# A change to a kernel

A Trainium2 kernel in raw Bass. Each change is traced through the code before it is run; then its result is given, and at the end why.

## The inputs

From the reference program:

~~~python
D_MODEL = 1024
BATCH = 1
SEQ = 2048
DEPTH = 1
CHUNK = 64
N_MEM = 256
ROPE_THETA = 10000.0
EPS = 1e-6
NEG = -1e30
SWA_HEADS = 8
SWA_KV_HEADS = 2
SWA_GROUP = SWA_HEADS // SWA_KV_HEADS
SWA_HEAD_DIM = 64
SWA_WINDOW = 128
SWA_WIN_CHUNKS = SWA_WINDOW // CHUNK
MLA_HEADS = 4
MLA_Q_RANK = 192
MLA_KV_RANK = 128
MLA_NOPE_DIM = 64
MLA_ROPE_DIM = 32
MLA_QK_DIM = MLA_NOPE_DIM + MLA_ROPE_DIM
MLA_V_DIM = 64
MLA_QBLOCK = 128
MEM_HEADS = 4
MEM_HEAD_DIM = 64
COL_SWA_Q = SWA_HEADS * SWA_HEAD_DIM
COL_SWA_K = SWA_KV_HEADS * SWA_HEAD_DIM
COL_SWA_V = SWA_KV_HEADS * SWA_HEAD_DIM
COL_MLA_Q = MLA_Q_RANK
COL_MLA_KV = MLA_KV_RANK
COL_MLA_KR = MLA_ROPE_DIM
COL_MEM_Q = MEM_HEADS * MEM_HEAD_DIM
COL_SIZES = (COL_SWA_Q, COL_SWA_K, COL_SWA_V, COL_MLA_Q, COL_MLA_KV, COL_MLA_KR, COL_MEM_Q)
D_IN = sum(COL_SIZES)
SPLIT_POINTS = tuple(int(v) for v in np.cumsum(COL_SIZES)[:-1])
D_FF = 4 * D_MODEL
kernel_name = "hybrid_swa_mla_memxattn_block"
def setup_inputs(seed: int = 0) -> dict:
    key = jax.random.key(seed)
    ks = jax.random.split(key, 24)
    f32 = jnp.float32
    def w(k, shape, fan_in):
        return jax.random.normal(k, shape, f32) * (fan_in ** -0.5)
    def gain(k, shape):
        return 1.0 + 0.02 * jax.random.normal(k, shape, f32)
    L = DEPTH
    return {
        "x": jax.random.normal(ks[0], (BATCH, SEQ, D_MODEL), f32),
        "mem": jax.random.normal(ks[1], (BATCH, N_MEM, D_MODEL), f32),
        "g_attn": gain(ks[2], (L, D_MODEL)),
        "w_in": w(ks[3], (L, D_MODEL, D_IN), D_MODEL),
        "swa_q_norm": gain(ks[4], (L, SWA_HEAD_DIM)),
        "swa_k_norm": gain(ks[5], (L, SWA_HEAD_DIM)),
        "swa_sinks": 0.5 * jax.random.normal(ks[6], (L, SWA_HEADS), f32),
        "mla_q_a_norm": gain(ks[7], (L, MLA_Q_RANK)),
        "mla_w_uq": w(ks[8], (L, MLA_Q_RANK, MLA_HEADS * MLA_QK_DIM), MLA_Q_RANK),
        "mla_kv_a_norm": gain(ks[9], (L, MLA_KV_RANK)),
        "mla_w_ukv": w(ks[10], (L, MLA_KV_RANK, MLA_HEADS * (MLA_NOPE_DIM + MLA_V_DIM)), MLA_KV_RANK),
        "mla_q_norm": gain(ks[11], (L, MLA_QK_DIM)),
        "mla_k_norm": gain(ks[12], (L, MLA_QK_DIM)),
        "mem_norm": gain(ks[13], (L, D_MODEL)),
        "mem_w_kv": w(ks[14], (L, D_MODEL, 2 * MEM_HEADS * MEM_HEAD_DIM), D_MODEL),
        "mem_q_norm": gain(ks[15], (L, MEM_HEAD_DIM)),
        "mem_k_norm": gain(ks[16], (L, MEM_HEAD_DIM)),
        "w_o": w(ks[17], (L, MIX_WIDTH, D_MODEL), MIX_WIDTH),
        "g_ffn": gain(ks[18], (L, D_MODEL)),
        "w_ff1": w(ks[19], (L, D_MODEL, D_FF), D_MODEL),
        "w_ff2": w(ks[20], (L, D_FF, D_MODEL), D_FF),
    }
def setup_inputs(seed=0):
    import zlib
    import numpy as np
    out = dict(_drawn_inputs(seed))
    spreads = {}
    factors = {'g_attn': 8.0,
     'swa_q_norm': 8.0,
     'swa_k_norm': 8.0,
     'swa_sinks': 8.0,
     'mla_q_a_norm': 8.0,
     'mla_kv_a_norm': 8.0,
     'mla_q_norm': 8.0,
     'mla_k_norm': 8.0,
     'mem_norm': 8.0,
     'mem_q_norm': 8.0,
     'mem_k_norm': 8.0,
     'g_ffn': 9.482}
    for name, (base, spread) in spreads.items():
        noise = np.random.default_rng([zlib.crc32(name.encode()), seed]).standard_normal(out[name].shape)
        drawn = base * np.exp(spread * noise) if base else spread * noise
        out[name] = __import__('jax').numpy.asarray(drawn.astype(out[name].dtype))
    for name, factor in factors.items():
        out[name] = (out[name] * factor).astype(out[name].dtype)
    return out
~~~

## The kernel

This version passes the check below. Parts that the changes do not touch are left out, as marked.

~~~python
from contextlib import ExitStack
import numpy as np
import concourse.bass as bass
from concourse import mybir
ALU = mybir.AluOpType
ACT = mybir.ActivationFunctionType
AX = mybir.AxisListType
F32 = mybir.dt.float32
F32R = mybir.dt.float32r
P = 128
SEQ, DM, FF = 2048, 1024, 4096
NMEM = 256
KD = DM // P
NT = SEQ // P
# ... lines 15 to 17 left out
SH, SKV, SD = 8, 2, 64
# ... lines 19 to 21 left out
MH, MD = 4, 64
# ... lines 23 to 30 left out
HP = SH // 2
# ... lines 32 to 54 left out
def wait(eng, sem, value, alone=True):
    if not isinstance(value, int) or value > 0:
        eng.wait_ge(sem, value)
    if alone and not isinstance(value, int) and eng.engine in ALONE:
        eng.sem_inc(ALONE[eng.engine], 1)
# ... lines 60 to 77 left out
def products(pe, out, parts, st=None, first=True, last=True):
    n = len(parts) * 3
    j = 0
    for l_hi, l_lo, r_hi, r_lo in parts:
        for a, b in ((l_hi, r_hi), (l_hi, r_lo), (l_lo, r_hi)):
            ins = pe.matmul(out, a, b, start=(first and j == 0), stop=(last and j == n - 1))
            j += 1
    if st is not None:
        st.add(ins)
    return ins
# ... lines 88 to 93 left out
CW = 512
RQ, RL = 5, 3
KP, KR, VR = 3, 3, 4
# ... lines 97 to 151 left out
def early_visits(nc, ctx, A, S, R, x_at):
# ... lines 153 to 158 left out
    KB, HC = 1024, DM // 2
# ... lines 160 to 167 left out
    w_hi_done, w_lo_done = sem("w_hi_done"), sem("w_lo_done")
# ... lines 169 to 219 left out
    def half(pe, bank, v, a):
# ... lines 221 to 224 left out
        for k in range(HP):
            ins = products(pe, bank, [(m_hi[v % 2][:, k, :], m_lo[v % 2][:, k, :], w_hi[:, k, cols], w_lo[:, k, cols])],
                           first=k == 0, last=k == HP - 1)
        ins.then_inc(y_made, 1)
    def add(dve, bank, v, a):
        dve.wait_ge(y_made, 2 * v + a + 1)
        dve.wait_ge(x_loaded[v], 16)
        part = x2[v][:, a * HC:(a + 1) * HC]
# ... lines 233 to 240 left out
def opening(nc, c, sb, sem, ident, A, S, W, x, x_loaded, at, xT_hi1, xT_lo1, banks):
# ... lines 242 to 245 left out
    KB = 1024
# ... lines 247 to 256 left out
    g_mem, g_col, k_gain = sb("g_mem", [P, KD]), sb("g_col", [P, KD]), sb("k_gain", [P, 2, MD])
    stat = [sb(f"m_stat{b}", [P, 8]) for b in range(NMT)]
    half, junk = sb("m_half", [P, 8]), at["junk"]
# ... lines 260 to 264 left out
    w_hi_done, w_lo_done = sem("mem_w_hi_done"), sem("mem_w_lo_done")
    rows_turned, mT_hi_done, mT_lo_done = sem("mem_rows_turned"), sem("mem_T_hi_done"), sem("mem_T_lo_done")
    squared, averaged, rms = sem("mem_squared"), sem("mem_averaged"), sem("mem_rms")
    made, kept, k_squared, k_summed = sem("mem_made"), sem("mem_kept"), sem("mem_k_squared"), sem("mem_k_summed")
# ... lines 269 to 345 left out
    def vector(dve):
# ... lines 347 to 349 left out
        for k in range(KD):
            dve.wait_ge(w_hi_done, k + 1)
            dve.scalar_tensor_tensor(out=w_lo[:, k, :], in0=w_raw[:, k, :], scalar=g_mem[:, k:k + 1],
                                     in1=w_hi[:, k, :].bitcast(F32), op0=ALU.mult, op1=ALU.subtract).then_inc(w_lo_done, 1)
# ... lines 354 to 390 left out
    def tensor_products(pe):
        for b in range(NMT):
            pe.wait_ge(mT_lo_done, b + 1)
            for k in range(KD):
                if b == 0:
                    pe.wait_ge(w_lo_done, k + 1)
                ins = products(pe, pM[b], [(mT_hi[b][:, k, :], mT_lo[b][:, k, :], w_hi[:, k, :], w_lo[:, k, :])],
                               first=k == 0, last=k == KD - 1)
            ins.then_inc(made, 1)
# ... lines 400 to 415 left out
def front(nc, ctx, ident, A, S, W, R, X, E):
# ... lines 417 to 425 left out
    with ExitStack() as c:
        def sb(name, shape, dt=F32):
            return c.enter_context(nc.sbuf_tensor("p_" + name, shape, dt))
        def ps(name, shape):
            return c.enter_context(nc.psum_tensor("p_" + name, shape, F32))
# ... lines 431 to 445 left out
        turned = sb("turned", [P, SH + SKV, SD])
# ... lines 447 to 540 left out
        def first(t):
# ... lines 542 to 549 left out
        with nc.Block() as block:
            @block.sync
            def _(sp):
# ... lines 553 to 595 left out
                def store_l(t, hi, lo):
                    for j, dst in enumerate((S["q_mla"], S["k_mla"])):
                        wait(sp, l_hi_done, t.n * 2 + 1 + j)
                        sp.dma_start(dst[0].rearrange("c p t -> p c t")[:, :, span(t)], hi[j][:, :, :].bitcast(F32)).then_inc(l_stored[j], 16)
                        wait(sp, l_lo_done, t.n * 2 + 1 + j)
                        sp.dma_start(dst[1].rearrange("c p t -> p c t")[:, :, span(t)], lo[j][:, :, :].bitcast(F32)).then_inc(l_stored[j], 16)
                def drain(ta, tb, tc):
                    sp.wait_ge(projected, NT * B_PE)
                    sp.wait_ge(m_stored, 32 * QT)
                    for done in l_stored:
                        sp.wait_ge(done, 32 * QT)
# ... lines 607 to 779 left out
            def _(ac):
                ac.preload_act_table(ACT.Exp)
                O["scalar"](ac)
                def prepare():
                    O["scalar_keys"](ac)
                    wait(ac, sink_loaded, 16)
                    for n in range(2):
                        for e in range(2):
                            half = slice(e * CHUNK, (e + 1) * CHUNK)
                            ac.activation(sink[half, n * HP:(n + 1) * HP], sink_raw[half, :].rearrange("p (k e) -> p k e", e=2)[:, :, e],
                                          ACT.Copy, scale=1.0 / SCALE).then_inc(sink_made, 1)
                    wait(ac, up_loaded, 16 * 3)
                    wait(ac, g_up_loaded, 16 * 3)
                    for k, (r, w) in enumerate(UP):
                        ac.activation(up_his[k][0:r, :], up_raw[k][0:r, :], ACT.Copy, scale=g_up[0:r, k:k + 1]).then_inc(up_hi, 1)
# ... lines 795 to 828 left out
                def scale_latents(t, turn):
# ... lines 830 to 832 left out
                    st.add(ac.activation(lat[:, 0:2, :].rearrange("p a q -> p (a q)")[:, 0:LQR], proj[:, C_QA:C_KVA], ACT.Copy,
                                         scale=stat[:, 14:15]))
# ... lines 835 to 846 left out
                def exponent(t):
                    wait(ac, w_dve, t.n * W_DVE + 4)
                    ac.activation(prob[:, :, 0:KEYS + 1], prob[:, :, 0:KEYS + 1], ACT.Exp, scale=SCALE).then_inc(exp_done, 1)
# ... lines 850 to 991 left out
            def _(dve):
# ... lines 993 to 1093 left out
                def latent_low(t, j, src, hi, lo):
                    wait(dve, l_hi_done, t.n * 2 + 1 + j)
                    dve.tensor_tensor(lo[j][:, :, :], src[:, 0:LC * P].rearrange("p (c q) -> p c q", q=P),
                                      hi[j][:, :, :].bitcast(F32), ALU.subtract).then_inc(l_lo_done, 1)
# ... lines 1098 to 1217 left out
            def _(pe):
                def cut(t, j, inside=None):
# ... lines 1220 to 1223 left out
                    for k in range(KD):
# ... lines 1225 to 1228 left out
                        ins = products(pe, pP[(t.b + j) % 2][:, 0:z - a],
                                       [(xT_hi[t.b][:, k, :], xT_lo[t.b][:, k, :], W["in_hi"][:, k, a:z], W["in_lo"][:, k, a:z])],
                                       first=k == 0, last=k == KD - 1)
                    ins.then_inc(projected, 1)
                def up(t, j):
                    k, e = j // 3, j % 3
                    hi, lo = (uq_hi[:, k, :], uq_lo[:, k, :]) if k < 2 else (ukv_hi[:, :], ukv_lo[:, :])
# ... lines 1236 to 1409 left out
    def last_stores(sp):
        rows, b = slice((NT - 1) * P, NT * P), (NT - 1) % 2
        for j, dst in enumerate((S["q_mla"], S["k_mla"])):
            for e, part in enumerate((last_hi, last_lo)):
                sp.dma_start(dst[e].rearrange("c p t -> p c t")[:, :, rows], part[j][:, :, :].bitcast(F32)).then_inc(l_stored[j], 16)
# ... lines 1415 to 1417 left out
ROWS_BLK = 512
HD = DM // 2
HF = FF // 2
KH = KD // 2
UNITS = HF // P
NOPS = 7
P1, P6, P5, P2, P7, P4, P3 = range(NOPS)
def load_w1(eng, F, n, par, c):
    for i in range(2):
        eng.dma_start(F["w1_raw"][par][:, i, :, :], F["w1_view"][:, :, bass.ds(c * P + i * HF, P)]).then_inc(F["w1_loaded"][par], 16)
# ... lines 1428 to 1435 left out
def mlp(nc, ctx, F, A, S, out, bank):
# ... lines 1437 to 1439 left out
    base = F["base"]
    def at(name, shape, off, dt=F32):
        return nc.alloc_sbuf_tensor_at(f"f_{name}", shape, dt, offset=base + off)
    def sem(name):
        return ctx.enter_context(nc.semaphore(f"f_{name}"))
    KB = 1024
    HI, LO, SLOT, SUMS, TMP = (124 * KB, 140 * KB, 116 * KB), (132 * KB, 148 * KB, 156 * KB), 80 * KB, (108 * KB, 172 * KB), 164 * KB
    KEEP = [[178, 180, 182, 184, 202, 204, 114], [188, 190, 192, 194, 196, 198, 200]]
    t_hi = F["t_hi"] + [at(f"t_hi{j}", [P, KH, ROWS_BLK], HI[j - 4], F32R) for j in range(4, NOPS)]
    t_lo = F["t_lo"] + [at(f"t_lo{j}", [P, KH, ROWS_BLK], LO[j - 4], F32R) for j in range(4, NOPS)]
    t_raw = F["t_raw"] + [at(f"t_raw{j}", [P, KH, ROWS_BLK], LO[j - 4]) for j in range(4, NOPS)]
    w1_hi = [at(f"w1_hi{j}", [P, KH, P], SLOT + 4 * KB * j, F32R) for j in range(NOPS)]
    w1_lo = [at(f"w1_lo{j}", [P, KH, P], SLOT + 4 * KB * j + 2 * KB, F32R) for j in range(NOPS)]
    w1_raw, w1_loaded = F["w1_raw"], F["w1_loaded"]
# ... lines 1454 to 1468 left out
    r3 = [at(f"r3{k}", [P, HD], r3_at[k]) for k in range(KT)]
    r1 = [at(f"r1{k}", [P, HD], places[k]) for k in range(KT)]
    r4 = [at(f"r4{k}", [P, HD], places[KT + k]) for k in range(KT)]
    tmp = [at(f"tmp{b}", [P, HD], TMP + 4 * KB + 2 * KB * b) for b in range(2)]
# ... lines 1473 to 1479 stand in the diff
    c11_read, c22_read, c21_read, c12_read = sem("c11_read"), sem("c22_read"), sem("c21_read"), sem("c12_read")
    a11_made, a22_made, a12_made, a21_made = sem("a11_made"), sem("a22_made"), sem("a12_made"), sem("a21_made")
    a11_relued, a22_relued = sem("a11_relued"), sem("a22_relued")
    a_summed = sem("a_summed")
# ... lines 1484 to 1494 left out
    read_of = {P1: p1_kept, P6: u2_made, P5: c22_read, P2: c11_read, P7: u3_made, P4: c21_read, P3: c12_read}
# ... lines 1496 to 1504 left out
    def is_unit(u, n):
        return isinstance(u.n, int) and u.n == n
    def left(u, j):
        raw, sums = w1_raw[u.par], w1_sum[u.par]
        return {P1: raw[:, 0, 0:KH, :], P2: raw[:, 0, KH:, :], P4: raw[:, 1, KH:, :], P7: raw[:, 1, 0:KH, :],
                P5: sums[:, 0, :, :], P6: sums[:, 1, :, :], P3: sums[:, 2, :, :]}[j]
    STEPS = NOPS * KT
    Q1, Q2, Q6, Q7, Q4, Q5, Q3 = range(NOPS)
# ... lines 1513 to 1535 left out
    def load_t(sp, p, j):
        wait(sp, made[j], UNITS * p)
        sp.dma_start(t_raw[j][:, :, :], S["hop"][p, j]).then_inc(t_loaded[j], 16)
    def sum_w1(pool, u, half):
        raw, sums = w1_raw[u.par], w1_sum[u.par]
        a11_, a12_, a21_, a22_ = raw[:, 0, 0:KH, :], raw[:, 0, KH:, :], raw[:, 1, 0:KH, :], raw[:, 1, KH:, :]
        if half == 0:
            wait(pool, w1_loaded[u.par], 32 * (u.pair + 1))
            wait(pool, w_lo_done, split_count(unit_at(0, 0, 0), P3) if is_unit(u, 2) else NOPS * (u.n - 1))
# ... lines 1545 to 1551 left out
    def split_count(u, j):
        if is_unit(u, 0) and j in (P4, P3):
            return j + 2
        if is_unit(u, 1) and j == P1:
            return P7 + 2
        return NOPS * u.n + j + 1
    def split_w1_hi(ac, u, j):
        wait(ac, w1_loaded[u.par], 32 * (u.pair + 1))
        if j in (P5, P6, P7, P3):
            wait(ac, w_summed, 4 * u.n + {P5: 1, P6: 2, P7: 3, P3: 4}[j])
        wait(ac, made[j], u.n)
        ac.activation(w1_hi[j][:, :, :], left(u, j), ACT.Copy).then_inc(w_hi_done, 1)
    def split_w1_lo(dve, u, j):
        wait(dve, w_hi_done, split_count(u, j))
        dve.tensor_tensor(w1_lo[j][:, :, :], left(u, j), w1_hi[j][:, :, :].bitcast(F32), ALU.subtract).then_inc(w_lo_done, 1)
    def keep_p1(ac, u):
        wait(ac, made[P1], u.n + 1)
        wait(ac, c11_read, u.n)
# ... lines 1570 to 1579 stand in the diff
        wait(sp, w_summed, 4)
        load_w1(sp, F, 2, 0, 2)
        T["last_sums"](sp)
        def store(u, ks=range(NOPS)):
            of_unit = ((a11, a11_made, u.n + 1), (a12, a12_made, u.n + 1), (s2, a_summed, 4 * u.n + 2),
                       (a21, a_summed, 4 * u.n + 3), (a22, a22_made, u.n + 1), (s1, a_summed, 4 * u.n + 1),
                       (s4, a_summed, 4 * u.n + 4))
            for k in ks:
                x, done, count = of_unit[k]
                wait(sp, done, count)
                cols = slice(u.p * ROWS_BLK, (u.p + 1) * ROWS_BLK)
                sp.dma_start(S["aop"][k, bass.ds(u.c, 1), :, cols].rearrange("a p t -> (a p) t"), x[u.par][:, :]).then_inc(stored[u.par], 16)
        def load_right(n):
            if n == 0:
                wait(sp, made[P3], N1)
# ... lines 1595 to 1597 left out
        def load_step(s):
            q, k = s // KT, s % KT
            if s < AR:
                wait(sp, made[s // 2], N1)
            else:
                wait_used(sp, s - AR)
            if q == 0:
                wait(sp, stored[k % 2], 16 * NOPS * ((UNITS + k) // 2 + 1))
            sp.dma_start(a_raw[s % AR][:, :], S["aop"][q, k]).then_inc(a_loaded[s % AR], 16)
            if s < WRG:
                wait(sp, w_lo_done, NOPS * N1)
# ... lines 1609 to 1628 left out
        def body(at):
# ... lines 1630 to 1645 left out
            if later is not None:
                wait(sp, w_lo_done, NOPS * (later.n - 2) + 6)
# ... lines 1648 to 1660 left out
    def gpsimd(pool):
        def sum_a(u):
# ... lines 1663 to 1665 left out
            wait(pool, stored[b], 16 * NOPS * u.pair)
# ... lines 1667 to 1684 left out
        def body(at):
            if is_unit(at(0), 1):
                T["turned_left"](pool)
            if is_unit(at(0), UNITS):
                wait(pool, t_lo_done, 2 * NOPS)
# ... lines 1690 to 1707 left out
    def scalar(ac):
        def split_t(p, j):
            wait(ac, t_loaded[j], 16 * (p + 1))
            ac.activation(t_hi[j][:, :, :], t_raw[j][:, :, :], ACT.Copy).then_inc(t_hi_done, 1)
        def square(a, u, read, relued, done):
# ... lines 1713 to 1716 left out
            ac.activation(x, x, ACT.Square).then_inc(done, 1)
# ... lines 1718 to 1729 left out
        first = unit_at(0, 0, 0)
        for j in range(4, NOPS):
            if j == P4:
                split_w1_hi(ac, unit_at(0, 0, 1), P1)
# ... lines 1734 to 1744 stand in the diff
            if is_unit(u, UNITS):
                split_w1_hi(ac, v, P1)
                split_t(1, P4)
                split_t(1, P3)
            if v is not None:
                if not is_unit(u, UNITS) and not is_unit(u, 0):
# ... lines 1751 to 1755 left out
            if is_unit(u, N1 - 1):
# ... lines 1757 to 1762 left out
            if is_unit(u, N1 - 1):
# ... lines 1764 to 1770 left out
            if v is not None:
                split_w1_hi(ac, v, P4)
                if turns:
                    split_t(1, P2)
                split_w1_hi(ac, v, P3)
# ... lines 1776 to 1780 left out
                for b in range(8):
                    wait(ac, y_made, b + 1)
                    ac.activation(y2[:, b, :], banks2[b][:, :], ACT.Copy).then_inc(y_read, 1)
            split_step(s)
# ... lines 1785 to 1791 stand in the diff
            dve.scalar_tensor_tensor(out=x, in0=x, scalar=0.0, in1=x, op0=ALU.max, op1=ALU.mult).then_inc(done, 1)
        def split_step(s):
            q, k = s // KT, s % KT
            w, a = s % WRG, s % AR
# ... lines 1796 to 1819 left out
                    ins = dve.tensor_tensor(xs(q, b), src, xs(q, b), ALU.add)
                    if q == Q5:
                        ins.then_inc(c22_added, 1)
                        ins = dve.tensor_tensor(y2[:, b, :], src, y2[:, b, :], ALU.add)
                ins.then_inc(y_read, 1)
# ... lines 1825 to 1831 stand in the diff
            split_w1_lo(dve, first, j)
            if j != P7:
                split_t(0, j)
        def body(at):
            u, v = at(0), at(1)
            turns = is_unit(u, UNITS - 1)
            if is_unit(u, 1):
                T["turned_left"](dve)
            if is_unit(u, UNITS):
                split_w1_lo(dve, v, P1)
                split_t(1, P4)
            elif v is not None and not is_unit(u, 0):
                split_w1_lo(dve, v, P1)
            wait(dve, made[P6], u.n + 1)
# ... lines 1846 to 1848 left out
            dve.tensor_tensor(u2[:, :], bank[P6][:, :], p1[:, :], ALU.add).then_inc(u2_made, 1)
            if v is not None:
# ... lines 1851 to 1853 left out
                if is_unit(u, UNITS):
                    split_t(1, P3)
            wait(dve, made[P5], u.n + 1)
            wait(dve, u2_made, u.n + 1)
            wait(dve, c12_read, u.n)
            dve.tensor_tensor(u4[:, :], bank[P5][:, :], u2[:, :], ALU.add).then_inc(u4_made, 1)
            if is_unit(u, N1 - 1):
# ... lines 1861 to 1863 left out
            wait(dve, made[P2], u.n + 1)
            wait(dve, stored[u.par], 16 * NOPS * u.pair)
            dve.tensor_tensor(a11[u.par][:, :], bank[P2][:, :], p1[:, :], ALU.add).then_inc(c11_read, 1)
            if is_unit(u, N1 - 1):
# ... lines 1868 to 1872 left out
            wait(dve, made[P7], u.n + 1)
            wait(dve, c21_read, u.n)
            wait(dve, c22_read, u.n)
            dve.tensor_tensor(u3[:, :], bank[P7][:, :], u2[:, :], ALU.add).then_inc(u3_made, 1)
            wait(dve, u3_made, u.n + 1)
            dve.tensor_tensor(a22[u.par][:, :], bank[P5][:, :], u3[:, :], ALU.add).then_inc(c22_read, 1)
# ... lines 1879 to 1882 left out
            wait(dve, made[P4], u.n + 1)
            dve.tensor_tensor(a12[u.par][:, :], bank[P4][:, :], u3[:, :], ALU.add).then_inc(c21_read, 1)
            square(a12, u, c21_read, a12_made)
            if v is not None:
                split_w1_lo(dve, v, P4)
                if turns:
                    split_t(1, P2)
            wait(dve, made[P3], u.n + 1)
            wait(dve, u4_made, u.n + 1)
            dve.tensor_tensor(a21[u.par][:, :], bank[P3][:, :], u4[:, :], ALU.add).then_inc(c12_read, 1)
            square(a21, u, c12_read, a21_made)
            if v is not None:
                split_w1_lo(dve, v, P3)
# ... lines 1896 to 1906 left out
    def tensor(pe):
        def body(at):
            u, v = at(0), at(1)
            for j in (P6, P5, P2, P7):
                if is_unit(u, 0):
                    if j < 4:
                        continue
                    T["bank_left"](pe, j)
                product(pe, u, j)
            if v is not None:
                product(pe, v, P1)
            product(pe, u, P4)
            if is_unit(u, 0):
                T["bank_left"](pe, P3)
            product(pe, u, P3)
        each(pe, body)
        for q in range(NOPS):
            for g in range(KT // 2):
                s = KT * q + 2 * g
                wait(pe, w2_lo_done, s + 2)
                wait(pe, a_lo_done, s + 2)
                for b in range(8):
                    if q == 0 and g == 0:
                        if b:
                            wait(pe, read_of[(None, P1, P6, P2, P7, P5, P4, P3)[b]], N1)
                    elif g == 0:
                        wait(pe, y_read, 8 * (q - 1) + b + 1)
                    tok = slice(b * P, (b + 1) * P)
                    ins = products(pe, banks2[b][:, :], [(a_hi[x % AR][:, tok], a_lo[x % AR][:, tok], w2_hi[x % WRG][:, :], w2_lo[x % WRG][:, :])
                                                         for x in (s, s + 1)], first=g == 0, last=g == KT // 2 - 1)
# ... lines 1937 to 1940 left out
    T.update(sync=sync, gpsimd=gpsimd, scalar=scalar, vector=vector, tensor=tensor)
    return T
def attend_and_project(nc, ctx, ident, F, A, S, R, E, banks, M):
# ... lines 1944 to 1948 left out
    HC = DM // 2
    RX, RW = 4, 3
    TB = 32
    def cols(u):
        return slice(u * UQ, (u + 1) * UQ)
# ... lines 1954 to 1974 left out
    N, NUNITS = len(steps), len(units)
# ... lines 1976 to 2000 left out
    for U, x in enumerate(units):
        first, last = chunk_slot[x["chunks"][0]], chunk_slot[x["chunks"][-1]]
# ... lines 2003 to 2009 left out
        if U % 4 == 3:
            last = U + 1 == NUNITS
# ... lines 2012 to 2027 left out
    RAMP = -6
    visits, portion_slot = [], []
    LOCAL_OF = (range(NE, 8), range(8, 11), range(11, 13), range(13, NT), ())
    for u in range(NU + 1):
        local = [(t, 0) for t in LOCAL_OF[u]]
        other = [(t, 1) for t in range(QT * u - QT, QT * u)] if u else []
        if u == NU:
            first = ready[u - 1]
# ... lines 2036 to 2039 left out
        lo, n = first_slot[u] if u else RAMP, 2 * (len(local) + len(other))
        hi = first_slot[u + 1]
# ... lines 2042 to 2068 left out
    for v, (t, part) in enumerate(visits):
        first, half, last = (portion_slot[v * 2 * KH + i] for i in (0, KH - 1, 2 * KH - 1))
# ... lines 2071 to 2116 left out
        for part, s in enumerate(lows):
# ... lines 2118 to 2120 left out
    for half in range(2):
# ... lines 2122 to 2138 left out
    KB = 1024
# ... lines 2140 to 2145 left out
    def sem(name):
        return ctx.enter_context(nc.semaphore(f"a_{name}"))
# ... lines 2148 to 2170 left out
    hT = [sb(f"hT{b}", [P, KD, P], at=(192 + 4 * b) * KB) for b in range(2)]
    wo_raw = [sb(f"wo_raw{b}", [P, DM], at=(192 + 4 * b) * KB) for b in range(RW)]
    tsum = sb("tsum", [P, 3, KH, P], at=200 * KB)
    g_col = sb("g_col", [P, KD], at=206 * KB)
    half_ = sb("half", [P, 1], at=206 * KB + 64)
# ... lines 2176 to 2189 left out
    w_hi_done, w_lo_done, g_loaded = sem("w_hi_done"), sem("w_lo_done"), sem("g_loaded")
# ... lines 2191 to 2194 left out
    turned, kept, summed = sem("turned"), sem("kept"), sem("summed")
    x2_stored = [sem(f"x2_stored{b}") for b in range(RX)]
    h_stored = [sem(f"h_stored{b}") for b in range(2)]
# ... lines 2198 to 2214 left out
    def turned_bank(t, e):
        return pO[1][:, :].rearrange("p (k q) -> p k q", q=P) if e and t >= NT - QT else pX
# ... lines 2217 to 2219 left out
    def store_sums(sp, t, half):
# ... lines 2221 to 2223 left out
        for k in (2 * half, 2 * half + 1):
            j, src = sums[k]
            sp.wait_ge(summed, t // 2 * 4 + k + 1)
            sp.dma_start(S["hop"][a, j, :, :, rows], src).then_inc(h_stored[1] if j == P5 else t_stored, 16)
    def last_sums(sp):
        for half in range(2):
            store_sums(sp, NT - 1, half)
    def all_turned(eng):
        eng.wait_ge(h_stored[0], 32 * NT // 2)
        eng.wait_ge(h_stored[1], 32 * NT // 2)
        eng.wait_ge(t_stored, 48 * NT // 2)
    def all_rows(sp):
# ... lines 2236 to 2238 left out
    def sync(sp):
        rest = min(min(at[x]) for x in ("kp_load", "q_load", "ql_load", "k_load", "v_load"))
        for s in slots:
            if s == rest:
                for done in (*R["front_l_stored"], R["front_m_stored"]):
                    sp.wait_ge(done, 32 * NT)
# ... lines 2245 to 2267 left out
            for n in of("v_load", s):
                U, j, w = pieces[n]
                hd, b, T = units[U]["hd"], n % VR, CW // P
                sp.wait_ge(pv_done, piece_last[n - VR] + 1)
                sp.dma_start(vals[:, b, 0:w // P, :, :].bitcast(F32).rearrange("p t e d -> p (t e d)"),
                             S[hd["v"]][:, hd["h"], j * T:j * T + w // P, :, :].rearrange("p t e d -> p (t e d)")).then_inc(v_loaded[b], 16)
            for k in of("wo_load", s):
                wait(sp, w_lo_done, k + 1 - RW)
# ... lines 2276 to 2282 left out
            for v in of("x_load", s):
                t, part = visits[v]
# ... lines 2285 to 2295 left out
                if v == 0:
                    R["last_stores"](sp)
                    with nc.allow_non_contiguous_dma(reason="one gain per feature"):
                        sp.dma_start(g_col[:, :], A["g_ffn"][0].rearrange("(k p) -> p k", p=P)).then_inc(g_loaded, 16)
            for v in of("x2_store", s):
                t, part = visits[v]
                sp.wait_ge(added, 2 * v + 2)
                sp.dma_start(S["x2" if part else "x_local"][t * P:(t + 1) * P, :], x2[v % RX][:, :]).then_inc(x2_stored[v % RX], 16)
            for t in of("h_store", s):
                a, r, e = t // 8, t % 8 // 2, t % 2
                rows = slice(r * P, (r + 1) * P)
                sp.wait_ge(kept, 2 * t + 2)
                if not e:
                    sp.dma_start(S["hop"][a, P1, :, :, rows], hT[0][:, 0:KH, :]).then_inc(h_stored[0], 16)
                    sp.dma_start(S["hop"][a, P2, :, :, rows], hT[0][:, KH:, :]).then_inc(h_stored[0], 16)
                else:
                    sp.dma_start(S["hop"][a, P3, :, :, rows], hT[1][:, KH:, :]).then_inc(h_stored[1], 16)
            for t, half in of("t_store", s):
                store_sums(sp, t, half)
            for j in of("t_load", s):
                sp.wait_ge(pv_done, N)
                sp.wait_ge(h_stored[0], 32 * NT // 4)
                sp.wait_ge(h_stored[1], 32 * NT // 4)
                sp.wait_ge(t_stored, 48 * NT // 4)
                sp.dma_start(F["t_raw"][j][:, :, :], S["hop"][0, j]).then_inc(F["t_loaded"][j], 16)
# ... lines 2321 to 2327 left out
    def gpsimd(pool):
# ... lines 2329 to 2344 left out
        for s in slots:
# ... lines 2346 to 2364 left out
            for t, half in of("t_sum", s):
                own, prev, done = hT[1], hT[0], t // 2 * 4
                if half == 0:
                    pool.wait_ge(kept, 2 * t + 2)
                    if t == NT - 1:
                        pool.wait_ge(F["t_lo_done"], NOPS)
                    wait(pool, t_stored, 48 * (t // 2))
                    pool.tensor_tensor(tsum[:, 0, :, :], own[:, KH:, :], own[:, 0:KH, :], ALU.subtract).then_inc(summed, 1)
                    wait(pool, summed, done + 1)
                    pool.tensor_tensor(own[:, 0:KH, :], own[:, 0:KH, :], prev[:, 0:KH, :], ALU.subtract).then_inc(summed, 1)
                else:
                    pool.tensor_tensor(tsum[:, 1, :, :], tsum[:, 0, :, :], prev[:, 0:KH, :], ALU.add).then_inc(summed, 1)
                    wait(pool, summed, done + 3)
                    pool.tensor_tensor(tsum[:, 2, :, :], prev[:, KH:, :], tsum[:, 1, :, :], ALU.subtract).then_inc(summed, 1)
            for n, half in of("w_sum", s):
# ... lines 2380 to 2383 left out
                if n == 1:
                    pool.wait_ge(y_made, 2 * NV)
                    pool.wait_ge(F["t_lo_done"], 5)
                M["sum_w1"](pool, unit_at(0, 0, n), half)
    def scalar(ac):
        ac.preload_act_table(ACT.Exp)
        for s in slots:
            if 0 <= s < N:
# ... lines 2392 to 2394 left out
                scale = float(units[U]["hd"]["D"]) ** -0.5
# ... lines 2396 to 2399 left out
                if d0 >= 0:
                    ac.activation(dst[CHUNK:, d0:d0 + CHUNK], zeros[CHUNK:, 0:CHUNK], ACT.Copy)
                    ac.activation(dst[0:CHUNK, d0:], src[0:CHUNK, d0:], ACT.Exp, scale=scale)
                    ac.activation(dst[CHUNK:, d0 + CHUNK:], src[CHUNK:, d0 + CHUNK:], ACT.Exp, scale=scale).then_inc(exp_done, 1)
                else:
                    ac.activation(dst[:, :], src[:, :], ACT.Exp, scale=scale).then_inc(exp_done, 1)
                if on_act[s]:
                    wait(ac, pv_done, s + 1 - RP)
                    ac.activation(p_hi[s % RP][:, :], src[:, :], ACT.Exp, scale=scale).then_inc(hi_act, 1)
            for U in of("turn", s):
                ac.wait_ge(row_turned, U + 1)
                ac.wait_ge(q_loaded[U % RQ], 16 * (U // RQ + 1))
                D = units[U]["hd"]["D"]
# ... lines 2413 to 2432 left out
            for v, ks in of("m_split", s):
                t, part = visits[v]
# ... lines 2435 to 2445 left out
            for t in of("square", s):
# ... lines 2447 to 2449 left out
                wait(ac, turned, 2 * t)
# ... lines 2451 to 2453 left out
            for t in of("norm", s):
                ac.wait_ge(squared, t + 1)
                ac.wait_ge(rms, 2 * t + 2)
                ac.activation(xn[:, :], x2[visit_of[t, 1] % RX][:, :], ACT.Copy, scale=stat[:, 2:3]).then_inc(normed, 1)
            for j in of("t_high", s):
                ac.wait_ge(F["t_loaded"][j], 16)
                ac.activation(F["t_hi"][j][:, :, :], F["t_raw"][j][:, :, :], ACT.Copy).then_inc(F["t_hi_done"], 1)
# ... lines 2461 to 2467 left out
    def take_h(dve, t, e):
        dve.wait_ge(turned, 2 * t + e + 1)
        if e == 0:
            wait(dve, g_loaded, 16)
            dve.wait_ge(w_lo_done, KH)
            wait(dve, summed, 4 * (t // 2))
# ... lines 2474 to 2482 stand in the diff
            src = pA[n % 2]
            dve.wait_ge(scored, n + 1)
            if n == units[U]["chunks"][0]:
                wait(dve, reduced, U)
# ... lines 2487 to 2491 left out
        def negate(U):
            last = units[U]["chunks"][-1]
            dve.wait_ge(max_done, last + 1)
# ... lines 2495 to 2497 left out
            dve.tensor_reduce(neg_max[:, :, 0], part_max[:, :, 0 if units[U]["hd"]["causal"] else 1:chunks[last][2] + 2], AX.X, ALU.max, negate=True
# ... lines 2499 to 2507 left out
        def scale(g, i):
            part = mixed[g // 2 % 2][:, (2 if i == 0 else 0) + g % 2, :]
            dve.wait_ge(spread, 2 * g + i + 1)
            dve.tensor_tensor(part, part, spread_bank(g, i), ALU.mult).then_inc(scaled, 1)
        def split_wo(k):
            dve.wait_ge(w_hi_done, k + 1)
            dve.tensor_tensor(w_lo[:, k, :], wo_raw[k % RW][:, :], w_hi[:, k, :].bitcast(F32), ALU.subtract).then_inc(w_lo_done, 1)
        def split_m(v, ks):
            t, part = visits[v]
            raw = some(mixed[t // QT % 2], ks)[:, :, t % QT * P:(t % QT + 1) * P] if part else swa[t % 2][:, :, :]
# ... lines 2518 to 2526 left out
        for s in slots:
# ... lines 2528 to 2533 left out
            for g, i in of("scale", s):
                if g < LAST:
                    scale(g, i)
# ... lines 2537 to 2558 left out
            for g, i in of("scale", s):
                if g == LAST:
                    scale(g, i)
            for v, ks in of("m_split", s):
                if v >= NV - QT:
                    split_m(v, ks)
            for v, a in of("added", s):
                if v >= NV - QT:
# ... lines 2567 to 2580 stand in the diff
        def chunk_scores(n):
            U, q, ch, w = chunks[n]
            b = chunk_piece[n] % KP
            pe.wait_ge(q_loaded[U % RQ], 16 * (U // RQ + 1))
            pe.wait_ge(kp_loaded[b], 16 * (chunk_piece[n] // KP + 1))
# ... lines 2586 to 2589 left out
        for s in slots:
            for n in of("chunk", s)[0::2]:
                chunk_scores(n)
            if 0 <= s < N:
# ... lines 2594 to 2603 left out
                keys = slice(k % (CW // P) * P, (k % (CW // P) + 1) * P)
# ... lines 2605 to 2617 left out
            if 0 <= r < N:
# ... lines 2619 to 2626 left out
                products(pe, pO[U % 2][0:VW, c0:], [(vt[:, 0, :], vt[:, 1, :], p_hi[r % RP][:, c0:], p_lo[r % RP][:, c0:])],
                         first=(k == 0), last=(r + 1 == end_of(U))).then_inc(pv_done, 1)
            for v, a, k in of("portion", s):
                b, part = m_of(v), visits[v][1]
# ... lines 2631 to 2642 left out
                if part and v == visit_of[0, 1]:
                    pe.wait_ge(w_lo_done, k + 1)
                ins = products(pe, y_bank(v, a)[:, :], [(m_hi[b][:, k, :], m_lo[b][:, k, :], high[:, k, cols_o], low[:, k, cols_o])],
                               first=(k == 0), last=(k == KH - 1))
# ... lines 2647 to 2654 left out
            for t, e in of("turn_h", s):
                pe.wait_ge(normed, t + 1)
                wait(pe, kept, 2 * t + (e if t < NT - QT else 0))
                wait(pe, scaled, count_to("spread", s - 1))
                for k in range(KH):
                    ins = pe.transpose(turned_bank(t, e)[:, k, :], xn[:, (e * KH + k) * P:(e * KH + k + 1) * P], ident[:, :])
                ins.then_inc(turned, 1)
            for g, i in of("spread", s):
                pe.wait_ge(inverted, g + 1)
                wait(pe, kept, count_to("turn_h", s))
# ... lines 2665 to 2673 left out
    def portions_made(eng):
        eng.wait_ge(y_made, 2 * NV)
    def rows_left(eng):
# ... lines 2677 to 2679 left out
    def turned_left(eng):
        all_turned(eng)
    def bank_left(pe, j):
        if j == P7:
            pe.wait_ge(added, 2 * NV)
        if j in (P4, P3):
# ... lines 2686 to 2692 stand in the diff
    A = dict(x=x, mem=mem, g_attn=g_attn, w_in=w_in, swa_q_norm=swa_q_norm, swa_k_norm=swa_k_norm,
             swa_sinks=swa_sinks, mla_q_a_norm=mla_q_a_norm, mla_w_uq=mla_w_uq, mla_kv_a_norm=mla_kv_a_norm,
             mla_w_ukv=mla_w_ukv, mla_q_norm=mla_q_norm, mla_k_norm=mla_k_norm, mem_norm=mem_norm,
             mem_w_kv=mem_w_kv, mem_q_norm=mem_q_norm, mem_k_norm=mem_k_norm, w_o=w_o, g_ffn=g_ffn,
# ... lines 2697 to 2699 left out
    S = dict(
# ... lines 2701 to 2705 left out
        x2=dram("x2", [SEQ, DM]), x_local=dram("x_local", [SEQ, DM]), hop=dram("hop", [2, NOPS, P, KH, ROWS_BLK]),
        aop=dram("aop", [NOPS, HF // P, P, 2 * ROWS_BLK]))
    with ExitStack() as ctx:
        alone = ctx.enter_context(nc.semaphore("alone"))
        for e in (nc.gpsimd, nc.sync, nc.tensor):
            ALONE[e.engine] = alone
        ident = ctx.enter_context(nc.sbuf_tensor("ident", [P, P], F32))
        R = rings(nc, ctx, nc.sbuf_base)
        with ExitStack() as c:
            W = dict(in_hi=c.enter_context(nc.sbuf_tensor("w_in_hi", [P, KD, DIN], F32R)), lo_at=nc.sbuf_base,
                     in_lo=c.enter_context(nc.sbuf_tensor("w_in_lo", [P, KD, DIN], F32R)))
            E = early_visits(nc, ctx, A, S, R, nc.sbuf_base)
            X = dict(x=[c.enter_context(nc.sbuf_tensor(f"p_x{b}", [P, DM], F32)) for b in range(2)],
                     loaded=[ctx.enter_context(nc.semaphore(f"p_x_loaded{b}")) for b in range(2)])
            R["last_stores"] = front(nc, ctx, ident, A, S, W, R, X, E)
        with ExitStack() as c:
            base = nc.sbuf_base
            F = dict(base=base,
                     w1_raw=[nc.alloc_sbuf_tensor_at(f"w1_raw{b}", [P, 2, KD, P], F32, offset=base + 65536 + 8192 * b) for b in range(2)],
                     w1_loaded=[ctx.enter_context(nc.semaphore(f"w1_loaded{b}")) for b in range(2)],
                     w1_view=A["w_ff1"][0].rearrange("(k p) f -> p k f", p=P))
            TOP = [base + 16384 * j for j in range(4)]
            F["t_hi"] = [nc.alloc_sbuf_tensor_at(f"f_t_hi{j}", [P, KH, ROWS_BLK], F32R, offset=o) for j, o in enumerate(TOP)]
# ... lines 2729 to 2739 stand in the diff
                def _(sp):
                    T["sync"](sp)
                    M["sync"](sp)
                @block.gpsimd
                def _(pool):
                    T["gpsimd"](pool)
                    M["gpsimd"](pool)
                @block.scalar
                def _(ac):
                    T["scalar"](ac)
                    M["scalar"](ac)
                @block.vector
                def _(dve):
                    T["vector"](dve)
                    M["vector"](dve)
                @block.tensor
                def _(pe):
                    T["tensor"](pe)
# ... lines 2758 to 2774 left out
~~~

## The check

Each version is built for the chip and then run in the instruction-level simulator with its race detector on. The run must end, and the outputs must be finite and agree with the reference within bounds. A version can fail by a data race, a semaphore race, a deadlock, NaN or inf, wrong values, a read of memory that it has not written, or a refusal by the build. The simulator fills memory that was never written with NaN and refuses most reads of bytes that still belong to an earlier tile.

## Change 1, to the kernel above

~~~diff
--- before.py
+++ after.py
@@ -1473,7 +1473,7 @@
     def xs(q, b):
         return y3[:, b, :] if q == Q2 else r3[8 + b][:, :]
     banks2 = [bank[7], bank[P1], bank[P6], bank[P2], bank[P7], bank[P5], bank[P4], bank[P3]]
-    t_loaded, t_hi_done, t_lo_done = F["t_loaded"], F["t_hi_done"], F["t_lo_done"]
+    t_loaded, t_hi_done, t_lo_done, t_half_done = F["t_loaded"], F["t_hi_done"], F["t_lo_done"], F["t_half_done"]
     w_summed, w_hi_done, w_lo_done = sem("w_summed"), sem("w_hi_done"), sem("w_lo_done")
     made = [sem(f"made{j}") for j in range(NOPS)]
     p1_kept, u2_made, u3_made, u4_made = sem("p1_kept"), sem("u2_made"), sem("u3_made"), sem("u4_made")
@@ -1570,10 +1570,16 @@
         ac.activation(p1[:, :], bank[P1][:, :], ACT.Copy).then_inc(p1_kept, 1)
     def product(pe, u, j):
         wait(pe, w_lo_done, split_count(u, j))
-        if isinstance(u.c, int) and u.c == 0:
-            wait(pe, t_lo_done, NOPS * u.p + j + 1)
+        fresh = isinstance(u.c, int) and u.c == 0
+        if fresh:
+            wait(pe, t_half_done, NOPS * u.p + j + 1)
         wait(pe, read_of[j], u.n)
-        products(pe, bank[j][:, :], [(w1_hi[j][:, k, :], w1_lo[j][:, k, :], t_hi[j][:, k, :], t_lo[j][:, k, :]) for k in range(KH)]).then_inc(made[j], 1)
+        for half in range(2):
+            if half and fresh:
+                wait(pe, t_lo_done, NOPS * u.p + j + 1)
+            ins = products(pe, bank[j][:, :], [(w1_hi[j][:, k, :], w1_lo[j][:, k, :], t_hi[j][:, k, :], t_lo[j][:, k, :])
+                                      for k in range(half * KH // 2, (half + 1) * KH // 2)], first=half == 0, last=half == 1)
+        ins.then_inc(made[j], 1)
     T = dict(load_t=load_t, sum_w1=sum_w1, split_w1_hi=split_w1_hi, split_w1_lo=split_w1_lo, keep_p1=keep_p1, product=product)
     def sync(sp):
         wait(sp, w_lo_done, split_count(unit_at(0, 0, 0), P4))
@@ -1734,11 +1740,14 @@
                 T["portions_made"](ac)
             if j == P7:
                 split_t(0, j)
+                T["late_kept"](ac, NT - 2)
             split_w1_hi(ac, first, j)
             if j == P3:
                 T["rows_left"](ac)
             if j != P7:
                 split_t(0, j)
+            if j == P4:
+                T["late_kept"](ac, NT - 1)
         def body(at):
             u, v = at(0), at(1)
             turns = is_unit(u, UNITS - 1)
@@ -1785,7 +1794,8 @@
     def vector(dve):
         def split_t(p, j):
             wait(dve, t_hi_done, NOPS * p + j + 1)
-            dve.tensor_tensor(t_lo[j][:, :, :], t_raw[j][:, :, :], t_hi[j][:, :, :].bitcast(F32), ALU.subtract).then_inc(t_lo_done, 1)
+            for part, done in ((slice(0, KH // 2), t_half_done), (slice(KH // 2, KH), t_lo_done)):
+                dve.tensor_tensor(t_lo[j][:, part, :], t_raw[j][:, part, :], t_hi[j][:, part, :].bitcast(F32), ALU.subtract).then_inc(done, 1)
         def square(a, u, read, done):
             wait(dve, read, u.n + 1)
             x = a[u.par][:, :]
@@ -1825,7 +1835,6 @@
         first = unit_at(0, 0, 0)
         for j in range(4, NOPS):
             if j == P4:
-                T["last_kept"](dve)
                 split_w1_lo(dve, unit_at(0, 0, 1), P1)
             if j == P7:
                 split_t(0, j)
@@ -2474,9 +2483,17 @@
             wait(dve, h_stored[t % 2], 32 * (t // 2))
         dve.tensor_tensor(hT[t % 2][:, e * KH:(e + 1) * KH, :], turned_bank(t, e),
                           over_width(g_col[:, e * KH:(e + 1) * KH], P), ALU.mult).then_inc(kept, 1)
-    def last_kept(dve):
+    def late_kept(ac, t):
         for e in range(2):
-            take_h(dve, NT - 1, e)
+            ac.wait_ge(turned, 2 * t + e + 1)
+            if e == 0:
+                ac.wait_ge(g_loaded, 16)
+                ac.wait_ge(w_lo_done, KH)
+                ac.wait_ge(summed, 4 * (t // 2))
+                ac.wait_ge(h_stored[t % 2], 32 * (t // 2))
+            for k in range(e * KH, (e + 1) * KH):
+                ins = ac.activation(hT[t % 2][:, k, :], turned_bank(t, e)[:, k - e * KH, :], ACT.Copy, scale=g_col[:, k:k + 1])
+            ins.then_inc(kept, 1)
     def vector(dve):
         def chunk_max(n):
             U, q, ch, w = chunks[n]
@@ -2567,14 +2584,13 @@
                     add(v, a)
             if s > N:
                 for t, e in of("turn_h", s):
-                    if t < NT - 1:
+                    if t < NT - 2:
                         take_h(dve, t, e)
             for j, part in of("t_low", s):
                 ks = slice(part * KH // 2, (part + 1) * KH // 2)
                 dve.wait_ge(F["t_hi_done"], j + 1)
                 ins = dve.tensor_tensor(F["t_lo"][j][:, ks, :], F["t_raw"][j][:, ks, :], F["t_hi"][j][:, ks, :].bitcast(F32), ALU.subtract)
-                if part:
-                    ins.then_inc(F["t_lo_done"], 1)
+                ins.then_inc(F["t_lo_done"] if part else F["t_half_done"], 1)
             for j in of("w_split", s):
                 M["split_w1_lo"](dve, first_unit, j)
     def tensor(pe):
@@ -2686,7 +2702,7 @@
             pe.wait_ge(kept, 2 * NT)
     return dict(sync=sync, gpsimd=gpsimd, scalar=scalar, vector=vector, tensor=tensor,
                 portions_made=portions_made, rows_left=rows_left, turned_left=turned_left, bank_left=bank_left,
-                last_kept=last_kept, last_sums=last_sums, all_rows=all_rows)
+                late_kept=late_kept, last_sums=last_sums, all_rows=all_rows)
 def hybrid_block(nc, x, mem, g_attn, w_in, swa_q_norm, swa_k_norm, swa_sinks, mla_q_a_norm, mla_w_uq,
                  mla_kv_a_norm, mla_w_ukv, mla_q_norm, mla_k_norm, mem_norm, mem_w_kv, mem_q_norm,
                  mem_k_norm, w_o, g_ffn, w_ff1, w_ff2, rope, out):
@@ -2729,11 +2745,11 @@
             F["t_lo"] = [nc.alloc_sbuf_tensor_at(f"f_t_lo{j}", [P, KH, ROWS_BLK], F32R, offset=o + 8192) for j, o in enumerate(TOP)]
             F["t_raw"] = [nc.alloc_sbuf_tensor_at(f"f_t_raw{j}", [P, KH, ROWS_BLK], F32, offset=o + 8192) for j, o in enumerate(TOP)]
             F["t_loaded"] = [ctx.enter_context(nc.semaphore(f"f_t_loaded{j}")) for j in range(NOPS)]
-            F["t_hi_done"], F["t_lo_done"] = (ctx.enter_context(nc.semaphore(f"f_t_{x}_done")) for x in ("hi", "lo"))
+            F["t_hi_done"], F["t_lo_done"], F["t_half_done"] = (ctx.enter_context(nc.semaphore(f"f_t_{x}_done")) for x in ("hi", "lo", "half"))
             banks = [c.enter_context(nc.psum_tensor(f"bank{b}", [P, 512], F32)) for b in range(8)]
             M = mlp(nc, ctx, F, A, S, out, banks)
             T = attend_and_project(nc, ctx, ident, F, A, S, R, E, banks, M)
-            for x in ("portions_made", "rows_left", "turned_left", "bank_left", "last_kept", "last_sums", "all_rows"):
+            for x in ("portions_made", "rows_left", "turned_left", "bank_left", "late_kept", "last_sums", "all_rows"):
                 M[x] = T[x]
             with nc.Block() as block:
                 @block.sync
~~~

### Trace

1. The diff, hunk by hunk.
 - `mlp`: takes in the new name `t_half_done`.
 - `product`: six k-product groups into `bank[j]` become two calls, over k 0..1 and k 2..3, with waits on `t_half_done` and then `t_lo_done` when `u.c == 0`.
 - `scalar` prologue: `late_kept(ac, NT - 2)` after `split_t(0, P7)`, and `late_kept(ac, NT - 1)` after `split_t(0, P4)`.
 - `split_t` on Vector: two subtractions over `t_lo[j]`, one per semaphore.
 - `vector` prologue: `last_kept(dve)` removed.
 - `late_kept`: Scalar copies `turned_bank` to `hT[t % 2]` with gain `g_col`, and increments `kept`.
 - attend `vector`: `take_h` now stops at t = 13; part 0 of `t_low` increments `t_half_done`.
 - Export names and one new semaphore.

2. `product`. KH = 8 // 2 = 4. For half 0, `0 * 4 // 2 = 0` to `1 * 4 // 2 = 2`; for half 1, 2 to 4. All four k are covered once. `products` sets start on `first and j == 0`, so only the first of 12 matmuls starts the bank, and only the last of the second call stops it. The skill's PSUM page wants `first_mm` once per group; that holds. `made[j]` rises on the final matmul, so readers see a whole sum.

3. Counts for `t_half_done`. Each j gives one increment in `t_low` (j = 0..3, part 0) and one in each `split_t`. These are the same places that give one `t_lo_done`, all on Vector. After part 0 of j = 0 the count is 1, the value `product` wants (`NOPS * 0 + 0 + 1`); P7 = 4 wants 5, the fifth increment. For p = 1, P3 = 6 wants 14, the last. The order by j is what `t_lo_done` already needs for the same formula. All of them ride on one engine's compute instructions, so they make no semaphore race.

4. Does half 0 of `product` read anything not yet made? It reads `t_hi[j][:, 0:2]` and `t_lo[j][:, 0:2]`. The subtraction that increments `t_half_done` itself waited `t_hi_done`, so `t_hi` is whole. Half 1 waits `t_lo_done`. `t_raw` and `t_lo` share bytes, but the first subtraction writes only columns 0:2 and the second reads only 2:4. Neither overwrites the other's source. In later units neither wait is taken, but PE has already passed both in c = 0. Reload at p = 1 waits `made[j]` at UNITS, after both halves of the sixteenth unit.

5. Waits on `t_lo_done` elsewhere: Pool waits 5, NOPS and `2 * NOPS`. The count per operand is still one, on the second half. Vector is strict FIFO by the skill's TensorE page, and the old `t_low` already signalled only on part 1, so the count still covers both halves.

6. `kept` now rises from two engines. Vector gives 2 per t for t = 0..13, or 28. Can Scalar's increments mix with those? `late_kept(14)` first waits `turned >= 29`. PE makes that turn after `wait(pe, kept, 2 * t + ...)`, where the `e` term is dropped if t >= NT - QT; either way (14, 0) waits 28. So Scalar's 29 follows every Vector increment. Every count has one possible meeting increment: closed.

7. Turn (14, 1). A 128-row tile over a 512-row block makes QT = 4 the natural value, so t = 14 is in the last group and needs only `kept >= 28`; its bank is `pO[1]`, not `pX`. So `turned` reaches 30 with no Scalar copy. That matters for `square` at t = 15, which waits `turned >= 30` on Scalar before `late_kept(14)` is reached. No self-wait there. Turn (15, 0) waits `kept >= 30`, which `late_kept(14)` gives; (15, 1) waits the same; `late_kept(15)` waits 31 and 32 and brings `kept` to 32.

8. PSUM conflicts. While Scalar reads `pX` for (14, 0), PE may write `pO[1]`: a different bank. PE returns to `pX` for t = 15 only at `kept >= 30`, after both reads. The final products P4 and P3 go through `bank_left`, which waits `kept` at `2 * NT` = 32. Closed for the two banks.

9. `hT` on Scalar. The waits of `take_h` are repeated: `g_loaded` 16, `w_lo_done` KH (this name is the attend function's own), `summed` 28, `h_stored[t % 2]` 224. For t = 14, seven even tiles store 2 x 16 each, or 224. For t = 15, seven odd tiles give 16 from P3 plus 16 from P5, again 224. `summed` 28 is four sums for each of seven pairs, so Pool's reads of the previous `hT` are over. `hT[t % 2][:, k, :]` gets [P, P] from index `k - e * KH`, 0..3, and scale is a [P, 1] float32 column. Scalar may read PSUM and write SBUF. Only the fourth copy signals, and Scalar is FIFO; the group of one `ACT.Copy` and two `ACT.Exp` with one increment has the same shape.

10. Vector lost a wait on `turned >= 32`. Does a later Vector write reach bytes that PE still reads for turn 15? Vector next writes `w1_lo[0]` (82 KB), `w1_lo[5]` (102 KB), `t_lo[5]` (148 KB) and `w1_lo[6]` (106 KB), then `split_t(0, P3)`. The last waits `t_hi_done` 7, which Scalar gives after `late_kept(15)` and hence after `turned` 32. So everything in `body` is still behind turn 15. For the earlier four, `w1_hi[5]` and `w1_hi[6]` next door were already written by Scalar without that wait, and `t_raw[5]` by a DMA. The placement of `xn` is left out, so these rest on neighbours, not on a printed address.

11. A cycle through the sync queue? `h_store` for 14 waits `kept >= 30` and for 15 waits 32. Before `late_kept(14)` Scalar needs `t_loaded[0..3]` and `t_loaded[P7]`; before `late_kept(15)` also `t_loaded[P4]`, `w1_loaded[1]` and `made[P1] >= 1`. The printed mlp sync holds none of these loads, so they are issued in the attend sync. If one stands behind a blocked `h_store`, it is a deadlock. `t_load` for j 0..3 needs only the first half of the tiles. The slots of `load_t` for P7 and P4 are in lines left out. The old order shows P7 loaded before `h_store(15)`, since Vector split it before `last_kept`; nothing printed fixes it against `h_store(14)`, nor P4 against `h_store(15)`.

12. Other engines in that cycle. Pool's `t_sum` for 15 waits `kept` 32 and `t_lo_done` 7; unit 0's P4 hi-split needs no sum, and P3's comes after `late_kept(15)`. `late_kept` needs Pool only up to `summed` 28, which needs `kept` 28. `made[P1]` is PE work in attend; even if queued behind turn 15, of `kept` that needs only 30, already given. PE's mlp `bank_left` wait comes after turn 15 in its queue. No cycle on printed lines.

13. Names: `late_kept` is defined, returned and copied into `M`; `last_kept` has no remaining printed use. `F["t_half_done"]` is created before `mlp` is called. One more semaphore against the 256 on the core, of which some are reserved, cannot be totalled from the printed lines.

14. Weighing: the riskiest new access is Scalar's write of `hT`, closed by `summed` 28 and `h_stored` 224, with `kept` kept in order by PE's wait at 28. The remaining doubt is a deadlock if a sync-queue load follows the blocked store, with an address overlap for Vector's early writes behind it. No printed line shows either, so the forecast is a pass.

Verdict before the run: it passes the check (chance of passing: 73 in 100).

### Result

The version failed with a data race.

~~~text
PsumBankConflict: PSUM bank conflict (core 0): PE WRITE(bank5) and the earlier Activation READ(bank5) both use PSUM bank 5, partitions 0-31, and nothing orders them: the earlier instruction is Activation instruction #1218 and engine PE is only synchronized with Activation instructions through #1210.
Prior Instruction I-12084 : ACT Activation out=[dt.float32@a_hT1_6770_set+896:[[1024, 128], [1, 128]]] in=[dt.float32@bank5_set+384:[[512, 128], [1, 128]], 0, dt.float32@a_g_col_6775_set+7:[[8, 128], [1, 1]], 0] func=ActivationFunctionType.Copy  update:S[a_kept]++1
Current Instruction I-19992 :  PE Matmult wait:S[f_t_half_done]>=6 out=[dt.float32@bank5_set:[[512, 128], [1, 512]]] in=[dt.float32r@f_t_hi5_6597_set:[[2048, 128], [1, 512]], dt.float32r@f_w1_hi5_6610_set:[[512, 128], [1, 128]]] start_tensor_calc=True stop_tensor_calc=False tile_size=(128, 128) tile_position=(0, 0) 
~~~

## Trying a fix

The earlier Activation read is `late_kept(ac, NT - 1)`, e = 1: `hT1`, gain column 7, eighth and last copy, incrementing `kept`. The PE write is half 0 of unit 0's `product(pe, u, P4)` into bank 5, waiting for `f_t_half_done` 6. Step 8 sends P4 and P3 through `bank_left`, but the printed `tensor` body calls it only for P7 and P3. Formerly `last_kept(dve)` preceded Vector's P4 splits, so P4's `w_lo_done` and `t_lo_done` waits covered the reads. Now Scalar calls `late_kept` after `split_t(0, P4)`, whose `t_hi_done` releases Vector and then PE; nothing covers the eight copies, #1211 to #1218 if consecutive. PE must wait for `kept` 32 before P4. `bank_left` already accepts P4; calling it there preserves Scalar's order. P3 already calls it.

~~~diff
--- before.py
+++ after.py
@@ -1925,4 +1925,6 @@
             if v is not None:
                 product(pe, v, P1)
+            if is_unit(u, 0):
+                T["bank_left"](pe, P4)
             product(pe, u, P4)
             if is_unit(u, 0):
~~~

`bank_left(pe, P4)` waits for `kept` at 32, which only the last copy of `late_kept(15)` completes, so PE writes bank 5 after every Scalar read. The copies need turns that PE issued earlier and nothing from unit 0's P4, so no cycle appears on printed lines; P3 already takes the same wait. What remains is another order that `last_kept` gave Vector silently, such as the address doubt of step 10. A pass is likely. Chance of passing: 83 in 100.

The patched version passed the check.

The run confirms that the wait for `kept` 32 before unit 0's P4 closes the bank conflict and that no second fault shows in this check; the patched version was not run on a chip. It cures the fault at the count the last copy gives. P4's first half can no longer overlap those copies; every wait for `t_half_done` stays, P4's included. The later P3 call waits for the same count and is now redundant; no other place needs mending on printed lines.

## Why change 1 failed

The Trainium skill's PSUM page gives the rule: two engines on one bank and quadrant need an order between them. A chip may be harmed: an overlap raises `PSUM_COLLISION` with bad reads, and an early matmul overwrites the turned rows.

The trace in hindsight. Step 8 took the condition `if j in (P4, P3)` inside `bank_left` as proof that it is called for P4. Reading the calls in `tensor` in order would have shown the gap.

Step 10 asked what Vector's removed block ordered, but only for SBUF bytes that Vector writes; it did not ask which PE waits had relied on `last_kept` standing ahead of `t_lo_done`. It also left `w1_lo[6]` resting on neighbours, though `split_w1_lo(dve, first, P3)` waits `w_hi_done` 8, which Scalar gives after `late_kept(15)`.

Step 1 miscounts: one call over four k, twelve matmuls, became two calls of six matmuls. Step 12 left out unit 0's P7 hi-split, which waits `w_summed` 3 from Pool between the two `late_kept` calls. Step 14 then ranked the `hT` write as riskiest, not the bank reads.

The deadlock doubted in step 11 does not arise in the patched version, which keeps the Scalar order. The overlap doubted in step 10 was not reported there either.

To carry over. When reads of a PSUM bank move to another engine, find the next access to that bank and quadrant by any other engine, here a matmul, and trace its waits to the moved reads; a guard function counts only when it is called before that access, and with an operand for which it issues the wait.
